# A change to a kernel

A Trainium2 kernel in Tile for eight cores. Each change is traced through the code before it is run; then its result is given, and at the end why.

## The inputs

From the reference program:

~~~python
D_MODEL = 1024
BATCH = 1
SEQ = 128
DEPTH = 1
DEC_BATCH = 1
DEC_SEQ = 512
PAST_LEN = 128
GRID_W = 64
N_HEADS = 6
HEAD_DIM = 64
V_DIM = 2 * HEAD_DIM
ATTN_QK_WIDTH = N_HEADS * 2 * HEAD_DIM
ATTN_V_WIDTH = N_HEADS * V_DIM
N_FOURIER_GROUPS = 4
FOURIER_GROUP_DIM = 64
FOURIER_WIDTH = N_FOURIER_GROUPS * FOURIER_GROUP_DIM
IN_WIDTH = 2 * ATTN_QK_WIDTH + ATTN_V_WIDTH + FOURIER_WIDTH + 2 * D_MODEL
N_EXPERTS = 16
CAPACITY_FACTOR = 2
D_FF = 2816
ROPE_THETA = 10000.0
Q_BLOCK = 128
EPS = 1e-6
SUBLN_EPS = 1e-5
N_MOD = 6
kernel_name = 'hybrid_diffusion_diffattn_fnet_ec'
_drawn_inputs = setup_float32
def setup_float32(seed: int = 0) -> dict:
    key = jax.random.key(0)
    ks = jax.random.split(key, 32)
    f32 = jnp.float32
    nrm = lambda k, shape, s: jax.random.normal(k, shape, f32) * s
    return {
        'x_prompt': nrm(ks[0], (BATCH, SEQ, D_MODEL), 1.0),
        'x_sample': nrm(ks[1], (DEC_BATCH, DEC_SEQ, D_MODEL), 1.0),
        'c': nrm(ks[2], (DEC_BATCH, D_MODEL), 1.0),
        'cache_k': nrm(ks[3], (DEC_BATCH, DEPTH, N_HEADS, PAST_LEN, 2 * HEAD_DIM), 1.0),
        'cache_v': nrm(ks[4], (DEC_BATCH, DEPTH, N_HEADS, PAST_LEN, V_DIM), 1.0),
        'c_ctx': nrm(ks[5], (D_MODEL,), 1.0),
        'w_mod': nrm(ks[6], (DEPTH, D_MODEL, N_MOD * D_MODEL), 0.5 * D_MODEL ** -0.5),
        'b_mod': nrm(ks[7], (DEPTH, N_MOD * D_MODEL), 0.02),
        'g_pre_mix': 1.0 + nrm(ks[8], (DEPTH, D_MODEL), 0.02),
        'g_post_mix': 1.0 + nrm(ks[9], (DEPTH, D_MODEL), 0.02),
        'g_pre_ffn': 1.0 + nrm(ks[10], (DEPTH, D_MODEL), 0.02),
        'g_post_ffn': 1.0 + nrm(ks[11], (DEPTH, D_MODEL), 0.02),
        'w_in': nrm(ks[12], (DEPTH, D_MODEL, IN_WIDTH), D_MODEL ** -0.5),
        'lam_q1': nrm(ks[13], (DEPTH, HEAD_DIM), 0.1),
        'lam_k1': nrm(ks[14], (DEPTH, HEAD_DIM), 0.1),
        'lam_q2': nrm(ks[15], (DEPTH, HEAD_DIM), 0.1),
        'lam_k2': nrm(ks[16], (DEPTH, HEAD_DIM), 0.1),
        'g_subln': 1.0 + nrm(ks[17], (DEPTH, V_DIM), 0.02),
        'w_proj_attn': nrm(ks[18], (DEPTH, ATTN_V_WIDTH, D_MODEL), ATTN_V_WIDTH ** -0.5),
        'w_proj_fourier': nrm(ks[19], (DEPTH, FOURIER_WIDTH, D_MODEL), FOURIER_WIDTH ** -0.5),
        'w_out': nrm(ks[20], (DEPTH, D_MODEL, D_MODEL), D_MODEL ** -0.5),
        'w_router': nrm(ks[21], (DEPTH, D_MODEL, N_EXPERTS), D_MODEL ** -0.5),
        'w_gate': nrm(ks[22], (DEPTH, N_EXPERTS, D_MODEL, D_FF), D_MODEL ** -0.5),
        'w_up': nrm(ks[23], (DEPTH, N_EXPERTS, D_MODEL, D_FF), D_MODEL ** -0.5),
        'w_down': nrm(ks[24], (DEPTH, N_EXPERTS, D_FF, D_MODEL), D_FF ** -0.5),
    }
def setup_float32(seed=0):
    import zlib
    import numpy as np
    out = dict(_drawn_inputs(seed))
    spreads = {}
    factors = {'g_post_ffn': 8.0, 'lam_k1': 2.902, 'lam_k2': 2.874, 'g_subln': 3.295}
    for name, (base, spread) in spreads.items():
        noise = np.random.default_rng([zlib.crc32(name.encode()), seed]).standard_normal(out[name].shape)
        drawn = base * np.exp(spread * noise) if base else spread * noise
        out[name] = __import__('jax').numpy.asarray(drawn.astype(out[name].dtype))
    for name, factor in factors.items():
        out[name] = (out[name] * factor).astype(out[name].dtype)
    return out
def setup_inputs():
    return {k: jnp.asarray(v).astype(jnp.bfloat16) for k, v in setup_float32(0).items()}
~~~

## The kernel

This version passes the check below. Parts that the changes do not touch are left out, as marked.

~~~python
import numpy as np
import concourse.bass as bass
from concourse import mybir
C8 = ("core_a", "core_b", "hbm")
F32 = mybir.dt.float32
BF = mybir.dt.bfloat16
ACT = mybir.ActivationFunctionType
ALU = mybir.AluOpType
AX = mybir.AxisListType
GROUPS = [list(range(8))]
NF = 2816
def input_shard_spec():
    e = (None, C8, None, None)
    return {"w_gate": e, "w_up": e, "w_down": e, "w_mod": (None, None, C8), "b_mod": (None, C8)}
def _tables():
# ... lines 16 to 18 left out
    ident = np.eye(128)
    swap = np.zeros((128, 128))
    for dst in range(128):
        i = dst % 32
        if i < 16:
            swap[dst + 16, dst] = -1.0
        else:
            swap[dst - 16, dst] = 1.0
# ... lines 27 to 32 left out
    consta = np.concatenate([ident, swap, i2, np.cos(ar), np.sin(ar)], 1).astype(np.float32)
# ... lines 34 to 46 left out
    return consta, constb, msk
def kernel(tc, ins, outs):
    nc = tc.nc
    V, S, G, T, SY = nc.vector, nc.scalar, nc.gpsimd, nc.tensor, nc.sync
    consta, constb, msk = _tables()
    d_ca = nc.inline_tensor(consta, name="consta")
    d_cb = nc.inline_tensor(constb, name="constb")
    d_msk = nc.inline_tensor(msk, name="mskt")
    pid = SY.partition_id()
    head = pid % 6
    def mm(out, lhsT, rhs, start, stop):
        return T.matmul(out, lhsT, rhs, start=start, stop=stop, skip_group_check=True)
    def hl(hi, lo, src, eng=None):
        S.copy(hi, src)
        V.tensor_tensor(lo, src, hi, ALU.subtract)
    wg, wu, wd = ins["w_gate"], ins["w_up"], ins["w_down"]
    last_w = []
    def wdma(out, in_):
        i = SY.dma_start(out=out, in_=in_)
        if len(last_w) >= 3:
            tc.add_manual_dep(
                i.ins, last_w[-3].ins.name, mybir.DependencyInfo(mybir.DependencyClass.Sync, mybir.DependencyReason.DATA), reason="pace"
# ... lines 69 to 71 left out
    import contextlib
    st = contextlib.ExitStack()
    with st:
        keep = st.enter_context(tc.sbuf_pool(name="keep", bufs=1))
        psum = st.enter_context(tc.psum_pool(name="psum", bufs=1))
        big = st.enter_context(tc.sbuf_pool(name="big", bufs=1))
        KB = 1024
        class Zone:
            def __init__(self, lo, hi):
                self.pos, self.hi = int((lo - 26) * KB), int((hi - 26) * KB)
            def tile(self, shape, dt, name, bufs=1):
                n = int(np.prod(shape[1:])) * (4 if dt == F32 else 2)
                n = (n + 31) // 32 * 32
                off = self.pos
                self.pos += n * bufs
                assert self.pos <= self.hi, (name, self.pos, self.hi)
                if bufs == 1:
                    return big.tile(shape, dt, name=name, offset=off)
                return lambda i: big.tile(shape, dt, name=f"{name}{i}", offset=off + (i % bufs) * n)
        nbank = [0]
        def bank(name, dt=F32, b=None):
            if b is None:
                b = nbank[0] % 8
                nbank[0] += 1
            return psum.tile([128, 512 if dt == F32 else 1024], dt, name=name, tag=f"ps{b}")
# ... lines 97 to 126 left out
        ident = keep.tile([128, 128], F32, name="identf")
        i2 = keep.tile([128, 64], F32, name="i2")
        idb = keep.tile([128, 128], BF, name="idb")
        ones = keep.tile([128, 128], F32, name="ones")
# ... lines 131 to 133 left out
        iota = keep.tile([128, 64], F32, name="iota")
        msks = keep.tile([128, 2], F32, name="msks")
        vT = keep.tile([128, 64], F32, name="vT")
        mall = keep.tile([128, 48, 2], F32, name="mall")
        a1x = keep.tile([128, 8, 80], F32, name="a1x")
        a2x = keep.tile([128, 8, 80], F32, name="a2x")
        g2x = keep.tile([128, 8, 80], F32, name="g2x")
        s2x = keep.tile([128, 8, 80], F32, name="s2x")
        xTo = keep.tile([128, 8, 80], F32, name="xTo")
        epsb = keep.tile([128, 1], F32, name="epsb")
# ... lines 144 to 150 stand in the diff
        att = Zone(99, 131)
        four = Zone(131, 171)
        wpo = Zone(171, 203)
        gpay = mix.tile([128, 8, 2, 80], F32, name="gpay")
        grec = mix.tile([128, 8, 2, 80], F32, name="grec")
        opay = mix.tile([128, 8, 2, 80], BF, name="opay")
        orec = mix.tile([128, 8, 2, 80], BF, name="orec")
# ... lines 158 to 169 stand in the diff
        SY.dma_start(out=xt[:, 2:4], in_=xsrc[:, 2:4])
        SY.dma_start(out=xt[:, 4], in_=ins["x_prompt"][0])
        G.memset(idb[:], 0.0)
        G.affine_select(idb[:], idb[:], [[-1, 128]], ALU.not_equal, 1.0, base=0, channel_multiplier=1)
        vrow = keep.tile([48, 128], BF, name="vrow")
        G.memset(vrow[:], 0.0)
        G.dma_start(out=vrow[32:38, :], in_=ins["b_mod"][0].rearrange("(k p) -> k p", p=128))
        for j, nm in enumerate(["g_pre_mix", "g_post_mix", "g_pre_ffn", "g_post_ffn"]):
# ... lines 178 to 203 stand in the diff
        V.tensor_tensor(mv[:, :, 2:4], cev, mv[:, :, 0:2], ALU.subtract)
        pm = bank("pm", F32, 0)
        for k in range(8):
            for c in range(6):
                mm(pm[:, c * 4:c * 4 + 4], wm[:, k, c * 128:(c + 1) * 128], mv[:, k, :], k == 0 and c == 0, k == 7)
        pv2 = bank("pv2", BF, 1)
        T.transpose(pv2[:, 0:48], vrow[:], idb[0:48, 0:48])
        V.tensor_copy(vT[:, 0:48], pv2[:, 0:48])
        ms = keep.tile([128, 6, 4], F32, name="ms")
# ... lines 213 to 219 stand in the diff
            )
            cc.wait_inc(cc.sems[0], 16, acquire=[mall[:]])
        def after(i, dep):
            tc.add_manual_dep(
                i.ins, dep.ins.name, mybir.DependencyInfo(mybir.DependencyClass.Sync, mybir.DependencyReason.DATA), reason="pace"
# ... lines 225 to 230 stand in the diff
        ck = mix.tile([128, 128], BF, name="ck")
        SY.dma_start(out=ck[:], in_=ins["cache_k"][0, 0, bass.ds(head, 1)].rearrange("o t d -> (o t) d"))
        vhi = att.tile([128, 6, 128], BF, name="vhi")
        vlo = att.tile([128, 6, 128], BF, name="vlo")
        cb = four.tile([128, 2, 1792], BF, name="cb")
        SY.dma_start(out=cb[:], in_=d_cb[:, :].rearrange("p (a f) -> p a f", a=2))
        lamr = mix.tile([128, 4, 64], BF, name="lamr")
        for j, nm in enumerate(["lam_q1", "lam_k1", "lam_q2", "lam_k2"]):
            G.dma_start(out=lamr[:, j, :], in_=ins[nm][0:1, :].broadcast_to([128, 64]))
        wpa = wpo.tile([128, 6, 1024], BF, name="wpa")
        wpf = wpo.tile([128, 2, 1024], BF, name="wpf")
        wo = wpo.tile([128, 8, 1024], BF, name="wo")
        SY.dma_start(out=wpa[:], in_=ins["w_proj_attn"][0].rearrange("(k p) f -> p k f", p=128))
        SY.dma_start(out=wpf[:], in_=ins["w_proj_fourier"][0].rearrange("(k p) f -> p k f", p=128))
        SY.dma_start(out=wo[:], in_=ins["w_out"][0].rearrange("(k p) f -> p k f", p=128))
        xo = mix.tile([80, 1024], BF, name="xo")
        SY.dma_start(out=xo[0:64], in_=ins["x_sample"][0, bass.ds(pid * 64, 64)])
        SY.dma_start(out=xo[64:80], in_=ins["x_prompt"][0, bass.ds(pid * 16, 16)])
        SY.dma_start(out=wr[:], in_=ins["w_router"][0].rearrange("(k p) e -> p k e", p=128))
# ... lines 250 to 252 left out
            return mall[:, 8 * i:8 * i + 8, :]
        def gv(j):
            return vT[:, 8 * j:8 * j + 8]
        ss = keep.tile([128, 5], F32, name="ss")
        junk = xpool.tile([128, 1024], BF, name="junk")
        xT = hpool.tile([128, 8, 640], BF, name="xT")
        for i in range(5):
            pb = bank("pxt", BF, 4 + i % 4)
            for k in range(8):
# ... lines 262 to 280 stand in the diff
        shm = keep.tile([128, 8, 2, 2], BF, name="shm")
        V.tensor_copy(shm[:, :, :, 0], mod(0))
        V.tensor_tensor(shm[:, :, :, 1], mod(0), shm[:, :, :, 0], ALU.subtract)
        hhi = hpool.tile([128, 8, 640], BF, name="hhi")
        hlo = hpool.tile([128, 8, 640], BF, name="hlo")
        for k in range(8):
            for s, sl in ((0, slice(0, 512)), (1, slice(512, 640))):
# ... lines 288 to 294 stand in the diff
                f = k == 0 and hx is hhi
                l = k == 7 and hx is hlo
                mm(bq[:], win[:, 0, k], hx[:, k, 0:512], f, l)
                mm(bp[:, 0:128], win[:, 0, k], hx[:, k, 512:640], f, l)
                if hx is hhi:
                    mm(bsh[:, 0:4], win[:, 0, k], shm[:, k].rearrange("p s h -> p (s h)"), f, k == 7)
                mm(bk[:], win[:, 1, k], hx[:, k, 0:512], f, l)
# ... lines 302 to 325 stand in the diff
        klo = att.tile([128, 768], BF, name="klo")
# ... lines 327 to 347 stand in the diff
        G.tensor_copy(vhi[:, 1:6], vf[:])
        G.tensor_tensor(vlo[:, 1:6], vf[:], vhi[:, 1:6], ALU.subtract)
        lt = mix.tile([128, 2, 64], F32, name="lt")
        V.tensor_tensor(lt[:], lamr[:, 0::2], lamr[:, 1::2], ALU.mult)
        V.reduce_sum(lam[:, 0:2], lt[:], axis=AX.X)
        S.activation(lam[:, 0:2], lam[:, 0:2], ACT.Exp)
        V.tensor_tensor(lam[:, 2:3], lam[:, 1:2], lam[:, 0:1], ALU.subtract)
# ... lines 355 to 365 stand in the diff
                    mm(b0[:], win[:, 3 + j, k], hx[:, k, 0:512], f, l)
# ... lines 367 to 380 stand in the diff
        alf = att.tile([128, 640], BF, name="al", bufs=2)
        sqf = att.tile([128, 128], F32, name="sq", bufs=2)
        on = att.tile([128, 5, 128], F32, name="on")
        bxs = [bank("bx0", F32, 4), bank("bx1", F32, 5)]
        st_ = {}
        def att_a(qi):
            q0 = qi * 128
            qs = slice(q0, q0 + 128)
            pr = qi == 4
# ... lines 390 to 393 left out
            bs = [bank("bs", F32, 2 * (qi % 2)), bank("bs", F32, 2 * (qi % 2) + 1)]
            if pr:
                for c in range(2):
                    rr = slice(64 * c, 64 * c + 64)
                    o = bs[c][:, 0:128]
                    mm(o, qhi[rr, qs], khi[rr, 640:768], True, False)
                    mm(o, qlo[rr, qs], khi[rr, 640:768], False, False)
                    mm(o, qhi[rr, qs], klo[rr, 640:768], False, True)
                    V.reduce_max(mx[:, c:c + 1], o, axis=AX.X)
                V.tensor_scalar(mx[:, 4:6], mx[:, 0:2], -0.125, None, ALU.mult)
                for c in range(2):
                    S.activation(p[:, c, 0:128], bs[c][:, 0:128], ACT.Exp, scale=0.125, bias=mx[:, 4 + c:5 + c], accum_out=mx[:, 8 + c:9 + c])
            else:
                for c in range(2):
                    rr = slice(64 * c, 64 * c + 64)
                    b = bs[c]
                    mm(b[:], qhi[rr, qs], khi[rr, 128:640], True, False)
                    mm(b[:], qlo[rr, qs], khi[rr, 128:640], False, False)
                    mm(b[:], qhi[rr, qs], klo[rr, 128:640], False, True)
                    o = bxs[c][:, qs]
                    mm(o, qhi[rr, qs], khi[rr, 0:128], True, False)
                    mm(o, qlo[rr, qs], khi[rr, 0:128], False, True)
                    V.reduce_max(mx[:, c:c + 1], b[:], axis=AX.X)
                    V.reduce_max(mx[:, 2 + c:3 + c], o, axis=AX.X)
                V.tensor_tensor(mx[:, 4:6], mx[:, 0:2], mx[:, 2:4], ALU.max)
                V.tensor_scalar(mx[:, 4:6], mx[:, 4:6], -0.125, None, ALU.mult)
                for c in range(2):
                    S.activation(p[:, c, 0:128], bxs[c][:, qs], ACT.Exp, scale=0.125, bias=mx[:, 4 + c:5 + c], accum_out=mx[:, 8 + c:9 + c])
                    S.activation(p[:, c, 128:640], bs[c][:], ACT.Exp, scale=0.125, bias=mx[:, 4 + c:5 + c], accum_out=mx[:, 10 + c:11 + c])
                V.tensor_tensor(mx[:, 8:10], mx[:, 8:10], mx[:, 10:12], ALU.add)
            V.reciprocal(mx[:, 10:12], mx[:, 8:10])
            V.scalar_tensor_tensor(mx[:, 9:10], mx[:, 11:12], lam[:, 2:3], mx[:, 8:9], ALU.mult, ALU.mult)
            V.scalar_tensor_tensor(p[:, 0, 0:nk], p[:, 1, 0:nk], mx[:, 9:10], p[:, 0, 0:nk], ALU.mult, ALU.add)
        def att_b(qi):
            pr = qi == 4
            nk = 128 if pr else 640
            p, mx = st_[qi]
# ... lines 431 to 437 stand in the diff
            hl(ah[:, 0:n4], al[:, 0:n4], pt[:, 0:n4])
            if nt == 5:
                T.transpose(po[:, 128:256], p[:, 0, 512:640], ident[:])
                hl(ah[:, 512:640], al[:, 512:640], po[:, 128:256])
            seq = []
            for t in range(nt):
                vt = 5 if pr else t
                a = slice(t * 128, (t + 1) * 128)
                seq.append((ah[:, a], vhi[:, vt]))
                seq.append((al[:, a], vhi[:, vt]))
                if vt > 0:
                    seq.append((ah[:, a], vlo[:, vt]))
            for n, (l, r) in enumerate(seq):
                mm(po[:, 0:128], l, r, n == 0, n == len(seq) - 1)
            sq = sqf(qi)
            S.activation(sq[:], po[:, 0:128], ACT.Square, scale=mx[:, 10:11], accum_out=mx[:, 0:1])
            G.tensor_scalar(mx[:, 1:2], mx[:, 0:1], 1.0 / 128, 1e-5, ALU.mult, ALU.add)
            G.tensor_tensor(mx[:, 1:2], mx[:, 1:2], nhalf[:, 0:1], ALU.pow)
            V.tensor_scalar(on[:, qi], po[:, 0:128], mx[:, 10:11], mx[:, 1:2], ALU.mult, ALU.mult)
        bt = xz.tile([128, 8, 128], F32, name="bt")
        bh = four.tile([128, 5, 128], BF, name="bh")
        bl = four.tile([128, 5, 128], BF, name="bl")
        def dmm(out, terms):
            seq = []
            for idx, toff, r in terms:
                rh = cb[:, 0, 0:1536].rearrange("p (a t) -> p a t", a=3)[:, toff:toff + 2, r * 128:(r + 1) * 128]
                rl = cb[:, 1, 0:1536].rearrange("p (a t) -> p a t", a=3)[:, toff:toff + 2, r * 128:(r + 1) * 128]
                h_, l_ = (vhi[:, 5], vlo[:, 5]) if idx == 5 else (bh[:, idx], bl[:, idx])
                seq += [(h_, rh), (l_, rh), (h_, rl)]
            for n, (l, rr_) in enumerate(seq):
                mm(out, l, rr_, n == 0, n == len(seq) - 1)
        xh = four.tile([128, 2, 640], BF, name="xh")
        xl = four.tile([128, 2, 640], BF, name="xl")
        fmm = att.tile([128, 640], F32, name="fmm")
        def fft_a():
            G.tensor_tensor(bt[:, 6:8], vf[:, 0:2], vf[:, 2:4], ALU.add)
            G.tensor_tensor(bt[:, 2:4], vf[:, 0:2], vf[:, 2:4], ALU.subtract)
            G.tensor_tensor(bt[:, 0], bt[:, 6], bt[:, 7], ALU.add)
            G.tensor_tensor(bt[:, 1], bt[:, 6], bt[:, 7], ALU.subtract)
# ... lines 477 to 486 stand in the diff
                dstl = xl[:, :, 0:512].rearrange("p a (u r) -> p a r u", r=4)[:, :, r]
            else:
# ... lines 489 to 521 stand in the diff
        G.tensor_copy(kvp[:, 1], vhi[:, 5])
        free_zone(49, 89)
        gsub = keep.tile([128, 1], F32, name="gsub")
        V.tensor_scalar(gsub[:], vT[:, 38:39], 1.0 - (0.8 - 0.6 * float(np.exp(0.0))), msks[:, 0:1], ALU.mult, ALU.mult)
        pay = four.tile([128, 640], F32, name="pay")
        for i0, n in ((0, 4), (4, 1)):
            pt = bank("pot", F32, 6 + i0 // 4)
            for i in range(n):
                T.transpose(pt[:, i * 128:(i + 1) * 128], on[:, i0 + i], ident[:])
            sl = slice(i0 * 128, (i0 + n) * 128)
            V.scalar_tensor_tensor(pay[:, sl], pt[:, 0:n * 128], gsub[:], fmm[:, sl], ALU.mult, ALU.add)
        for sl, d0, w in ((slice(0, 512), 0, 64), (slice(512, 640), 64, 16)):
            hi = opay[:, :, 0, d0:d0 + w]
            lo = opay[:, :, 1, d0:d0 + w]
            hl(hi, lo, pay[:, sl].rearrange("p (s t) -> p s t", s=8))
        with tc.collective(replica_groups=GROUPS, shared_outs=[grec[:], orec[:], kvr[:]], sems=3) as cc:
            cc.remote_dma_broadcast_einops(
                grec[:].rearrange("p s a t -> p s (a t)"), gpay[:].rearrange("p s a t -> p s (a t)"), remote_sem=cc.sems[0], rearrange="R p S f -> S p R f"
            )
            cc.wait_inc(cc.sems[0], 16, acquire=[grec[:]])
# ... lines 542 to 548 left out
            cc.wait_inc(cc.sems[2], 16, acquire=[orec[:]])
        G.memset(bd[:], 0.0)
        G.memset(bd[0:64, 0:64], 1.0)
        G.memset(bd[64:128, 64:128], 1.0)
        G.memset(epsb[:], 1e-6)
        G.memset(win_t[:], 1e-37)
        for hh in range(2):
            G.affine_select(win_t[64 * hh:64 * hh + 64, :], win_t[64 * hh:64 * hh + 64, :], [[1, 960]], ALU.is_ge, 0.0, base=-448, channel_multiplier=-1)
        G.memset(winp[:], 1e-37)
        G.affine_select(winp[:], winp[:], [[1, 128]], ALU.is_ge, 0.0, base=0, channel_multiplier=-1)
# ... lines 559 to 564 stand in the diff
        V.tensor_copy(xTo[:], pxo[:, 0:640].rearrange("p (k t) -> p k t", k=8))
        tb = keep.tile([128, 8, 2, 3], F32, name="tb")
        V.tensor_tensor(tb[:, :, :, 0], mod(2), gv(1).unsqueeze(2).broadcast_to([128, 8, 2]), ALU.mult)
        V.tensor_tensor(tb[:, :, :, 1], mod(5), gv(3).unsqueeze(2).broadcast_to([128, 8, 2]), ALU.mult)
        V.tensor_scalar(tb[:, :, :, 2], mod(4), 1.0, None, ALU.add)
        V.tensor_tensor(tb[:, :, :, 2], tb[:, :, :, 2], gv(2).unsqueeze(2).broadcast_to([128, 8, 2]), ALU.mult)
        for s, sl in ((0, slice(0, 64)), (1, slice(64, 80))):
            w = sl.stop - sl.start
            for dst, src in ((a1x, tb[:, :, s, 0]), (a2x, tb[:, :, s, 1]), (g2x, tb[:, :, s, 2]), (s2x, mod(3)[:, :, s])):
                G.tensor_copy(dst[:, :, sl], src.unsqueeze(2).broadcast_to([128, 8, w]))
        for h in range(6):
            SY.dma_start(out=outs[2][0, 0, h], in_=kvr[:, h, 0])
            SY.dma_start(out=outs[3][0, 0, h], in_=kvr[:, h, 1])
# ... lines 578 to 582 left out
        mgh = tok.tile([128, 8, 80], BF, name="mgh")
        taf = tok.tile([128, 4, 80], F32, name="ta", bufs=1)
        tff = tok.tile([128, 4, 80], F32, name="tf", bufs=1)
        mgl = tok.tile([128, 8, 80], BF, name="mgl")
        for hf in range(2):
            pa, pf = bank("pa"), bank("pfb")
            for d4 in range(4):
                dt_ = hf * 4 + d4
                ds_ = slice(dt_ * 128, dt_ * 128 + 128)
                o = slice(d4 * 80, d4 * 80 + 80)
                for e in range(6):
                    for a in range(2):
                        mm(pa[:, o], wpa[:, e, ds_], orec[:, e, a], e == 0 and a == 0, e == 5 and a == 1)
                for e in range(2):
                    for a in range(2):
# ... lines 598 to 607 stand in the diff
            py = bank("py")
            for e4 in range(4):
                es = slice((hf * 4 + e4) * 128, (hf * 4 + e4 + 1) * 128)
                o = slice(e4 * 80, e4 * 80 + 80)
                for k in range(8):
                    mm(py[:, o], wo[:, k, es], mgh[:, k], k == 0, False)
                    mm(py[:, o], wo[:, k, es], mgl[:, k], False, k == 7)
            h4 = slice(hf * 4, hf * 4 + 4)
            v = py[:, 0:320].rearrange("p (k t) -> p k t", k=4)
            S.activation(ysq[:, h4], v, ACT.Square)
            V.tensor_copy(yT[:, h4], v)
        def norm_rstd(sqt, name):
            b = bank("pn")
            for k in range(8):
                mm(b[:, 0:80], ones[:], sqt[:, k], k == 0, k == 7)
            r = tok.tile([128, 80], F32, name=name)
            S.activation(r[:], b[:, 0:80], ACT.Sqrt, scale=1.0 / 1024, bias=epsb[:])
            V.reciprocal(r[:], r[:])
            return r[:].unsqueeze(1).broadcast_to([128, 8, 80])
        x1 = keep.tile([128, 8, 80], F32, name="x1")
        r1 = norm_rstd(ysq, "r1")
        V.tensor_tensor(yT[:], yT[:], r1, ALU.mult)
        V.tensor_tensor(yT[:], yT[:], a1x[:], ALU.mult)
        V.tensor_tensor(x1[:], xTo[:], yT[:], ALU.add)
# ... lines 632 to 634 left out
        V.tensor_tensor(h2[:], x1[:], r2, ALU.mult)
        V.tensor_tensor(h2[:], h2[:], g2x[:], ALU.mult)
        V.tensor_tensor(h2[:], h2[:], s2x[:], ALU.add)
# ... lines 638 to 642 left out
        pl = bank("pl")
        for k in range(8):
            mm(pl[:, 0:16], h2d[:, k], wrf[:, k], k == 0, k == 7)
        pl2 = bank("pl2")
# ... lines 647 to 650 left out
        for src, np_ in ((pl, 128), (pl2, 16)):
            sm = keep.tile([128, 2], F32, name=f"sm{np_}")
            ex = keep.tile([128, 16], F32, name=f"ex{np_}")
            V.reduce_max(sm[0:np_, 0:1], src[0:np_, 0:16], axis=AX.X, negate=True)
            S.activation(ex[0:np_], src[0:np_, 0:16], ACT.Exp, bias=sm[0:np_, 0:1], accum_out=sm[0:np_, 1:2])
            V.reciprocal(sm[0:np_, 1:2], sm[0:np_, 1:2])
            if np_ == 128:
                ev = ex[:].rearrange("p (s e) -> p s e", e=2)
                V.tensor_scalar(apay[0:64], ev[0:64, :, 0], sm[0:64, 1:2], None, ALU.mult)
                V.tensor_scalar(apay[64:128], ev[64:128, :, 1], sm[64:128, 1:2], None, ALU.mult)
            else:
                V.tensor_scalar(appay[:].rearrange("p s e -> p (s e)"), ex[0:16], sm[0:16, 1:2], None, ALU.mult)
        h2r = tok2.tile([80, 1024], BF, name="h2r")
        for hf in range(2):
            ph = bank("ph")
            for k4 in range(4):
                T.transpose(ph[0:80, k4 * 128:(k4 + 1) * 128], h2[:, hf * 4 + k4], ident[:])
            S.copy(h2r[:, hf * 512:(hf + 1) * 512], ph[0:80, :])
# ... lines 669 to 672 left out
        with tc.collective(replica_groups=GROUPS, shared_outs=[a1[:], apr[:], h2s[:], h2p[:]], sems=4) as cc:
            cc.remote_dma_broadcast_einops(a1[:].unsqueeze(2), apay[:].unsqueeze(2), remote_sem=cc.sems[0], rearrange="R p S f -> S p R f")
# ... lines 675 to 684 left out
        V.tensor_tensor(rd[:], i2[:].unsqueeze(1).broadcast_to([128, 8, 64]), a1[:].unsqueeze(2).broadcast_to([128, 8, 64]), ALU.mult)
        prow = bank("prow")
# ... lines 687 to 689 left out
        for r in range(8):
            V.scalar_tensor_tensor(jk[:], prow[:], a1[:, r:r + 1], win_t[:, 448 - 64 * r:960 - 64 * r], ALU.subtract, ALU.is_ge, accum_out=rank[:, r:r + 1])
        rdp = tok2.tile([128, 2, 128], F32, name="rdp")
        V.tensor_tensor(rdp[:], ident[:].unsqueeze(1).broadcast_to([128, 2, 128]), apr[:].unsqueeze(2).broadcast_to([128, 2, 128]), ALU.mult)
        prp = bank("prp")
        mm(prp[:, 0:256], ones[:], rdp[:].rearrange("p a b -> p (a b)"), True, True)
        rankp = keep.tile([128, 2], F32, name="rankp")
        for e in range(2):
            V.scalar_tensor_tensor(jk[:, 0:128], prp[:, e * 128:(e + 1) * 128], apr[:, e:e + 1], winp[:], ALU.subtract, ALU.is_ge, accum_out=rankp[:, e:e + 1])
        oh = tok2.tile([64, 8, 2, 64], BF, name="oh")
        ohp = tok2.tile([128, 2, 16], BF, name="ohp")
        for e in range(2):
            ps = slice(64 * e, 64 * e + 64)
            V.tensor_tensor(oh[:, :, e], iota[ps].unsqueeze(1).broadcast_to([64, 8, 64]), rank[ps].unsqueeze(2).broadcast_to([64, 8, 64]), ALU.is_equal)
        V.tensor_tensor(ohp[:], iota[:, 0:16].unsqueeze(1).broadcast_to([128, 2, 16]), rankp[:].unsqueeze(2).broadcast_to([128, 2, 16]), ALU.is_equal)
        for hf in range(2):
            pxe = bank("pxe")
            for k4 in range(4):
                ks = slice((hf * 4 + k4) * 128, (hf * 4 + k4 + 1) * 128)
# ... lines 709 to 711 left out
            for e in range(2):
                (S.copy if e else V.tensor_copy)(xe[:, hf * 4:hf * 4 + 4, e, 0:64], pv4[:, :, e])
        pxp = bank("pxp")
# ... lines 715 to 722 left out
        for e in range(2):
            G.tensor_tensor(ohg[:, :, e], oh[:, :, e], a1b[:, e].unsqueeze(2).broadcast_to([64, 8, 64]), ALU.mult)
        ohgp = tok2.tile([128, 2, 16], BF, name="ohgp")
        G.tensor_tensor(ohgp[:], ohp[:], apr[:].unsqueeze(2).broadcast_to([128, 2, 16]), ALU.mult)
        for e in range(2):
            G.memset(pg[e][:], 0.0)
            pt = bank("ptg", BF)
# ... lines 730 to 732 left out
            pt2 = bank("ptg2", BF)
# ... lines 734 to 743 left out
        for e in range(2):
            hid = hidf(e)
            for j0, j1 in groups:
                n = (j1 - j0) * 80
                bg, bu = bank("bg"), bank("bu")
                for b, wch in ((bg, 0), (bu, 1)):
                    for j in range(j0, j1):
                        jj, a = j // 2, j % 2
                        o = slice((j - j0) * 80, (j - j0 + 1) * 80)
# ... lines 753 to 758 left out
                V.tensor_tensor(hid[:, j0:j1].rearrange("p j t -> p (j t)"), sg[:, 0:n], bu[:, 0:n], ALU.mult)
# ... lines 760 to 762 left out
            pd = [bank("pd"), bank("pd")]
# ... lines 764 to 768 left out
            S.copy(ye[e][:, 0:512], pd[0][0:80, :])
# ... lines 770 to 774 left out
        for k in range(8):
            for hf in range(2):
                b = bank("pcb")
                for e in range(2):
                    mm(b[:, 0:320], ye[e][:, k * 128:(k + 1) * 128], pg[e][:, hf * 4:hf * 4 + 4].rearrange("p r t -> p (r t)"), e == 0, e == 1)
                (S.copy if hf else V.tensor_copy)(cp[:, hf * 4:hf * 4 + 4, k], b[:, 0:320].rearrange("p (r t) -> p r t", r=4))
# ... lines 781 to 785 left out
        for hf in range(2):
            b = bank("psm")
            for r in range(8):
                mm(b[:, 0:320], idb[:], cr[:, r, hf * 320:(hf + 1) * 320], r == 0, r == 7)
            h4 = slice(hf * 4, hf * 4 + 4)
            v = b[:, 0:320].rearrange("p (k t) -> p k t", k=4)
            S.activation(y2q[:, h4], v, ACT.Square)
            V.tensor_tensor(y2[:, h4], v, a2x[:, h4], ALU.mult)
        b = bank("pn2")
        for k in range(8):
            mm(b[:, 0:80], ones[:], y2q[:, k], k == 0, k == 7)
        r3 = fp.tile([128, 80], F32, name="r3")
        S.activation(r3[:], b[:, 0:80], ACT.Sqrt, scale=1.0 / 1024, bias=epsb[:])
        V.reciprocal(r3[:], r3[:])
        V.tensor_tensor(y2[:], y2[:], r3[:].unsqueeze(1).broadcast_to([128, 8, 80]), ALU.mult)
        V.tensor_tensor(y2[:], y2[:], x1[:], ALU.add)
        fr = fp.tile([80, 1024], BF, name="fr")
        for hf in range(2):
            ph = bank("phf")
            for k4 in range(4):
                T.transpose(ph[0:80, k4 * 128:(k4 + 1) * 128], y2[:, hf * 4 + k4], ident[:])
            (S.copy if hf else V.tensor_copy)(fr[:, hf * 512:(hf + 1) * 512], ph[0:80, :])
# ... lines 808 to 811 left out
        SY.dma_start(out=outs[1][0].rearrange("(r p) d -> p r d", r=8), in_=fin[0:64])
        S.dma_start(out=outs[0][0].rearrange("(r p) d -> p r d", r=8), in_=fin[64:80])
~~~

## The check

Each version is built for the chip and then run in the instruction-level simulator with its race detector on. The run must end, and the outputs must be finite and agree with the reference within bounds. A version can fail by a data race, a semaphore race, a deadlock, NaN or inf, wrong values, a read of memory that it has not written, or a refusal by the build. The simulator fills memory that was never written with NaN and refuses most reads of bytes that still belong to an earlier tile. Tile gives a tile its slot at its first write; tiles of one tag take their slots in the order in which the code first writes them, while other ready work may be reordered; a deadlock over slots is found when the kernel is built.

## Change 1, to the kernel above

~~~diff
--- before.py
+++ after.py
@@ -144,7 +144,7 @@
         wr = keep.tile([128, 8, 16], BF, name="wr")
         wrf = keep.tile([128, 8, 16], F32, name="wrf")
         lam = keep.tile([128, 4], F32, name="lam")
-        nhalf = keep.tile([128, 8], F32, name="nhalf")
+        nhalf = keep.tile([128, 10], F32, name="nhalf")
         mix = Zone(26, 49)
         hpool = Zone(49, 89)
         xpool = Zone(99, 131)
@@ -158,12 +158,12 @@
         kvp = mix.tile([128, 2, 128], BF, name="kvp")
         kvr = mix.tile([128, 8, 2, 128], BF, name="kvr")
         vrc = keep.tile([16, 128], BF, name="vrc")
-        S.dma_start(out=vrc[0:8, :], in_=ins["c"][0].rearrange("(k p) -> k p", p=128))
-        S.dma_start(out=vrc[8:16, :], in_=ins["c_ctx"].rearrange("(k p) -> k p", p=128))
+        SY.dma_start(out=vrc[0:8, :], in_=ins["c"][0].rearrange("(k p) -> k p", p=128))
+        SY.dma_start(out=vrc[8:16, :], in_=ins["c_ctx"].rearrange("(k p) -> k p", p=128))
         wm = xpool.tile([128, 8, 768], BF, name="wm")
         wmsrc = ins["w_mod"][0].rearrange("(k p) f -> p k f", p=128)
         for kh in range(2):
-            SY.dma_start(out=wm[:, 4 * kh:4 * kh + 4], in_=wmsrc[:, 4 * kh:4 * kh + 4])
+            S.dma_start(out=wm[:, 4 * kh:4 * kh + 4], in_=wmsrc[:, 4 * kh:4 * kh + 4])
         xt = xpool.tile([128, 5, 1024], BF, name="xt")
         xsrc = ins["x_sample"][0].rearrange("(i p) d -> p i d", p=128)
         SY.dma_start(out=xt[:, 0:2], in_=xsrc[:, 0:2])
@@ -178,26 +178,23 @@
             G.dma_start(out=vrow[8 * j:8 * j + 8, :], in_=ins[nm][0].rearrange("(k p) -> k p", p=128))
         G.dma_start(out=vrow[38:39, :], in_=ins["g_subln"][0:1, :])
         G.memset(ones[:], 1.0)
-        G.memset(nhalf[:], -0.5)
+        G.memset(nhalf[:, 0:5], -0.5)
+        G.memset(nhalf[:, 5:10], 0.5)
         G.tensor_copy(ident[:], idb[:])
-        ca = four.tile([128, consta.shape[1]], F32, name="ca")
-        SY.dma_start(out=ca[:], in_=d_ca[:, :])
-        swap = ca[:, 128:256]
-        rCf, rSf = ca[:, 320:832], ca[:, 832:1344]
         win = hpool.tile([128, 5, 8, 128], BF, name="win")
         winsrc = ins["w_in"][0].rearrange("(k p) f -> p k f", p=128)
         def win_load(j, base):
             return SY.dma_start(out=win[:, j], in_=winsrc[:, :, bass.ds(pid * 128 + base, 128)])
         win_load(0, 0)
+        man_st = contextlib.ExitStack()
+        man_st.enter_context(tc.manual_schedule(engines={mybir.EngineType.PE}))
         pv = bank("pv", BF, 1)
         T.transpose(pv[:, 0:16], vrc[:], idb[0:16, 0:16])
         cnd = keep.tile([128, 16], F32, name="cnd")
         V.tensor_copy(cnd[:], pv[:, 0:16])
         ce = keep.tile([128, 16], F32, name="ce")
-        S.activation(ce[:], cnd[:], ACT.Exp, scale=-1.0)
-        V.tensor_scalar(ce[:], ce[:], 1.0, None, ALU.add)
-        V.reciprocal(ce[:], ce[:])
-        V.tensor_tensor(ce[:], ce[:], cnd[:], ALU.mult)
+        S.activation(ce[:], cnd[:], ACT.Tanh, scale=0.5)
+        V.scalar_tensor_tensor(ce[:], ce[:], 1.0, cnd[:], ALU.add, ALU.mult)
         mv = keep.tile([128, 8, 4], BF, name="mv")
         cev = ce[:].rearrange("p (s k) -> p k s", s=2)
         V.tensor_copy(mv[:, :, 0:2], cev)
@@ -213,7 +210,7 @@
         mloc = keep.tile([128, 6, 2], F32, name="mloc")
         V.tensor_copy(ms[:], pm[:, 0:24].rearrange("p (c s) -> p c s", s=4))
         V.tensor_tensor(mloc[:], ms[:, :, 0:2], ms[:, :, 2:4], ALU.add)
-        mready = V.tensor_tensor(mloc[:], mloc[:], vT[:, 32:38].unsqueeze(2).broadcast_to([128, 6, 2]), ALU.add)
+        mready = V.scalar_tensor_tensor(mloc[:], mloc[:], 0.5, vT[:, 32:38].unsqueeze(2).broadcast_to([128, 6, 2]), ALU.mult, ALU.add)
         with tc.collective(replica_groups=GROUPS, shared_outs=[mall[:]], sems=1) as cc:
             cc.remote_dma_broadcast_einops(
                 mall[:].rearrange("p (r c) s -> p r (c s)", r=8), mloc[:].rearrange("p c s -> p (c s)"), remote_sem=cc.sems[0], repeat="R p f -> S p R f"
@@ -225,6 +222,10 @@
             )
         after(win_load(1, 768), mready)
         win_load(2, 1536)
+        ca = four.tile([128, consta.shape[1]], F32, name="ca")
+        SY.dma_start(out=ca[:], in_=d_ca[:, :])
+        swap = ca[:, 128:256]
+        rCf, rSf = ca[:, 320:832], ca[:, 832:1344]
         win_load(3, 2560)
         win_load(4, 3584)
         SY.dma_start(out=msks[:], in_=d_msk[bass.ds(pid, 1)].rearrange("o p t -> (o p) t"))
@@ -262,19 +263,30 @@
                 T.transpose(pb[:, k * 128:(k + 1) * 128], xt[:, i, k * 128:(k + 1) * 128], idb[:])
             V.tensor_copy(xT[:, :, i * 128:(i + 1) * 128], pb[:].rearrange("p (a b) -> p a b", a=8))
             S.activation(junk[:], xt[:, i], ACT.Square, accum_out=ss[:, i:i + 1])
-        rst = keep.tile([128, 5], F32, name="rst")
-        G.tensor_scalar(ss[:], ss[:], 1.0 / 1024, 1e-6, ALU.mult, ALU.add)
-        G.tensor_tensor(rst[:], ss[:], nhalf[:, 0:5], ALU.pow)
+        rst = keep.tile([128, 10], F32, name="rst")
         rd5 = xpool.tile([128, 5, 128], F32, name="rd5")
-        V.tensor_tensor(rd5[:], ident[:].unsqueeze(1).broadcast_to([128, 5, 128]), rst[:].unsqueeze(2).broadcast_to([128, 5, 128]), ALU.mult)
+        rd6 = xpool.tile([128, 5, 128], F32, name="rd6")
         rstb = four.tile([128, 640], F32, name="rstb")
-        b0, b1 = bank("brs0", F32, 2), bank("brs1", F32, 3)
-        mm(b0[:], ones[:], rd5[:, 0:4].rearrange("p a b -> p (a b)"), True, True)
-        mm(b1[:, 0:128], ones[:], rd5[:, 4], True, True)
-        S.copy(rstb[:, 0:512], b0[:])
-        S.copy(rstb[:, 512:640], b1[:, 0:128])
         stdr = four.tile([2, 640], F32, name="stdr")
-        V.reciprocal(stdr[:], rstb[0:2, :])
+        def rows():
+            G.tensor_scalar(rst[:, 0:5], ss[:], 1.0 / 1024, 1e-6, ALU.mult, ALU.add)
+            G.tensor_copy(rst[:, 5:10], rst[:, 0:5])
+            G.tensor_tensor(rst[:], rst[:], nhalf[:], ALU.pow)
+            idv = ident[:].unsqueeze(1).broadcast_to([128, 5, 128])
+            G.tensor_tensor(rd5[:], idv, rst[:, 0:5].unsqueeze(2).broadcast_to([128, 5, 128]), ALU.mult)
+            G.tensor_tensor(rd6[:], idv, rst[:, 5:10].unsqueeze(2).broadcast_to([128, 5, 128]), ALU.mult)
+        def rows_mm():
+            b0, b1 = bank("brs0", F32, 2), bank("brs1", F32, 5)
+            mm(b0[:], ones[:], rd5[:, 0:4].rearrange("p a b -> p (a b)"), True, True)
+            mm(b1[:, 0:128], ones[:], rd5[:, 4], True, True)
+            b2 = bank("brs2", F32, 6)
+            mm(b2[0:2, :], ones[:, 0:2], rd6[:, 0:4].rearrange("p a b -> p (a b)"), True, True)
+            mm(b1[0:2, 128:256], ones[:, 0:2], rd6[:, 4], True, True)
+            S.copy(rstb[:, 0:512], b0[:])
+            S.copy(rstb[:, 512:640], b1[:, 0:128])
+            S.copy(stdr[:, 0:512], b2[0:2, :])
+            S.copy(stdr[:, 512:640], b1[0:2, 128:256])
+        rows()
         gs1 = keep.tile([128, 8, 2], F32, name="gs1")
         V.tensor_scalar(gs1[:], mod(1), 1.0, None, ALU.add)
         V.tensor_tensor(gs1[:], gs1[:], gv(0).unsqueeze(2).broadcast_to([128, 8, 2]), ALU.mult)
@@ -288,7 +300,7 @@
                 g_ = gs1[:, k, s:s + 1]
                 S.activation(hhi[:, k, sl], xT[:, k, sl], ACT.Copy, scale=g_)
                 V.scalar_tensor_tensor(hlo[:, k, sl], xT[:, k, sl], g_, hhi[:, k, sl], ALU.mult, ALU.subtract)
-        bq, bk, bv, bp = bank("bq", F32, 0), bank("bk", F32, 1), bank("bv", F32, 2), bank("bp", F32, 3)
+        bq, bk, bp = bank("bq", F32, 0), bank("bk", F32, 1), bank("bp", F32, 3)
         bsh = bank("bsh", F32, 4)
         for k in range(8):
             for hx in (hhi, hlo):
@@ -302,24 +314,10 @@
                 mm(bp[:, 128:256], win[:, 1, k], hx[:, k, 512:640], False, l)
                 if hx is hhi:
                     mm(bsh[:, 4:8], win[:, 1, k], shm[:, k].rearrange("p s h -> p (s h)"), False, k == 7)
-        bsv = bank("bsv", F32, 5)
-        for s in range(2):
-            for k in range(8):
-                mm(bsv[0:2, s * 128:(s + 1) * 128], shm[:, k, s], win[:, 2, k], k == 0, k == 7)
-        swv = four.tile([2, 256], F32, name="swv")
-        S.copy(swv[:], bsv[0:2, 0:256])
-        for k in range(8):
-            for hx in (hhi, hlo):
-                f = k == 0 and hx is hhi
-                for i in range(4):
-                    mm(bv[:, i * 128:(i + 1) * 128], hx[:, k, i * 128:(i + 1) * 128], win[:, 2, k], f and i == 0, False)
-                mm(bp[:, 256:384], hx[:, k, 512:640], win[:, 2, k], f, False)
-        for i in range(4):
-            mm(bv[:, i * 128:(i + 1) * 128], stdr[:, i * 128:(i + 1) * 128], swv[:, 0:128], False, True)
-        mm(bp[:, 256:384], stdr[:, 512:640], swv[:, 128:256], False, True)
-        SY.dma_start(out=vhi[:, 0, :], in_=ins["cache_v"][0, 0, bass.ds(head, 1)].rearrange("o t d -> (o t) d"))
+            if k == 2:
+                rows_mm()
+        bv = bank("bv", F32, 2)
         zb = keep.tile([128, 4, 2], F32, name="zb")
-        V.reduce_sum(zb[:, 0:2], bsh[:, 0:8].rearrange("p (j s h) -> p j s h", j=2, s=2), axis=AX.X)
         qhi = att.tile([128, 640], BF, name="qhi")
         qlo = att.tile([128, 640], BF, name="qlo")
         khi = att.tile([128, 768], BF, name="khi")
@@ -327,21 +325,50 @@
         vf = four.tile([128, 5, 128], F32, name="vf")
         zff = four.tile([128, 640], F32, name="zf", bufs=2)
         t2f = four.tile([128, 512], F32, name="t2", bufs=2)
+        zts = [zff(0), zff(1)]
+        swv = four.tile([2, 256], F32, name="swv")
+        V.reduce_sum(zb[:, 0:2], bsh[:, 0:8].rearrange("p (j s h) -> p j s h", j=2, s=2), axis=AX.X)
+        for j, src in enumerate((bq, bk)):
+            zf = zts[j]
+            V.tensor_tensor(zf[:, 0:512], src[:], rstb[:, 0:512], ALU.mult)
+            S.activation(zf[:, 0:512], zf[:, 0:512], ACT.Identity, bias=zb[:, j, 0:1])
+        def vmm(k):
+            for hx in (hhi, hlo):
+                f = k == 0 and hx is hhi
+                for i in range(4):
+                    mm(bv[:, i * 128:(i + 1) * 128], hx[:, k, i * 128:(i + 1) * 128], win[:, 2, k], f and i == 0, False)
+                mm(bp[:, 256:384], hx[:, k, 512:640], win[:, 2, k], False, False)
+        def rope(j):
+            pofs, hi_, lo_, o = ((0, qhi, qlo, 0), (128, khi, klo, 128))[j]
+            zf, t2 = zts[j], t2f(j)
+            sw = bank("sw", F32, 6 + j)
+            mm(sw[:], swap, zf[:, 0:512], True, True)
+            G.tensor_tensor(zf[:, 0:512], zf[:, 0:512], rCf, ALU.mult)
+            V.tensor_tensor(zf[:, 512:640], bp[:, pofs:pofs + 128], rstb[:, 512:640], ALU.mult)
+            S.activation(zf[:, 512:640], zf[:, 512:640], ACT.Identity, bias=zb[:, j, 1:2])
+            V.tensor_tensor(t2[:], sw[:], rSf, ALU.mult)
+            V.tensor_tensor(zf[:, 0:512], zf[:, 0:512], t2[:], ALU.add)
+            hl(hi_[:, o:o + 640], lo_[:, o:o + 640], zf[:])
+        for k in range(3):
+            vmm(k)
+        rope(0)
+        for k in range(3, 5):
+            vmm(k)
+        rope(1)
+        bsv = bank("bsv", F32, 5)
+        for s in range(2):
+            for k in range(8):
+                mm(bsv[0:2, s * 128:(s + 1) * 128], shm[:, k, s], win[:, 2, k], k == 0, k == 7)
+        S.copy(swv[:], bsv[0:2, 0:256])
+        for k in range(5, 8):
+            vmm(k)
+        for i in range(4):
+            mm(bv[:, i * 128:(i + 1) * 128], stdr[:, i * 128:(i + 1) * 128], swv[:, 0:128], False, True)
+        mm(bp[:, 256:384], stdr[:, 512:640], swv[:, 128:256], False, True)
+        SY.dma_start(out=vhi[:, 0, :], in_=ins["cache_v"][0, 0, bass.ds(head, 1)].rearrange("o t d -> (o t) d"))
         pc = bank("pc", BF, 5)
         T.transpose(pc[:, 0:128], ck[:], idb[:])
         V.tensor_copy(khi[:, 0:128], pc[:, 0:128])
-        for j, (src, pofs, hi_, lo_, o) in enumerate(((bq, 0, qhi, qlo, 0), (bk, 128, khi, klo, 128))):
-            zf, t2 = zff(j), t2f(j)
-            V.tensor_tensor(zf[:, 0:512], src[:], rstb[:, 0:512], ALU.mult)
-            S.activation(zf[:, 0:512], zf[:, 0:512], ACT.Identity, bias=zb[:, j, 0:1])
-            sw = bank("sw", F32, 6 + j)
-            mm(sw[:], swap, zf[:, 0:512], True, True)
-            V.tensor_tensor(zf[:, 512:640], bp[:, pofs:pofs + 128], rstb[:, 512:640], ALU.mult)
-            S.activation(zf[:, 512:640], zf[:, 512:640], ACT.Identity, bias=zb[:, j, 1:2])
-            G.tensor_tensor(zf[:, 0:512], zf[:, 0:512], rCf, ALU.mult)
-            V.tensor_tensor(t2[:], sw[:], rSf, ALU.mult)
-            V.tensor_tensor(zf[:, 0:512], zf[:, 0:512], t2[:], ALU.add)
-            hl(hi_[:, o:o + 640], lo_[:, o:o + 640], zf[:])
         for i in range(4):
             S.activation(vf[:, i], bv[:, i * 128:(i + 1) * 128], ACT.Copy, scale=rst[:, i:i + 1])
         S.activation(vf[:, 4], bp[:, 256:384], ACT.Copy, scale=rst[:, 4:5])
@@ -355,11 +382,12 @@
         V.tensor_scalar(lam[:, 2:3], lam[:, 2:3], -(0.8 - 0.6 * float(np.exp(0.0))), None, ALU.add)
         xz = Zone(59, 69)
         gef = xz.tile([128, 640], F32, name="ge", bufs=2)
-        def gate(j, ba, bb):
-            ge = gef(j)
-            b0 = bank("bg0", F32, ba)
-            b1 = bank("bg1", F32, bb)
-            for k in range(8):
+        gb = {}
+        def gate_mm(j, ba, bb, k0, k1):
+            if k0 == 0:
+                gb[j] = bank("bg0", F32, ba), bank("bg1", F32, bb)
+            b0, b1 = gb[j]
+            for k in range(k0, k1):
                 for hx in (hhi, hlo):
                     f = k == 0 and hx is hhi
                     l = k == 7 and hx is hlo
@@ -367,14 +395,15 @@
                     mm(b1[:, 0:128], win[:, 3 + j, k], hx[:, k, 512:640], f, l)
                     if hx is hhi:
                         mm(b1[:, 128:132], win[:, 3 + j, k], shm[:, k].rearrange("p s h -> p (s h)"), False, k == 7)
-            V.reduce_sum(zb[:, 2 + j], b1[:, 128:132].rearrange("p (s h) -> p s h", s=2), axis=AX.X, negate=True)
+        def gate_fin(j):
+            ge = gef(j)
+            b0, b1 = gb[j]
+            V.reduce_sum(zb[:, 2 + j], b1[:, 128:132].rearrange("p (s h) -> p s h", s=2), axis=AX.X)
+            V.tensor_scalar(zb[:, 2 + j], zb[:, 2 + j], 0.5, None, ALU.mult)
             V.tensor_tensor(ge[:, 0:512], b0[:], rstb[:, 0:512], ALU.mult)
             V.tensor_tensor(ge[:, 512:640], b1[:, 0:128], rstb[:, 512:640], ALU.mult)
-            S.activation(ge[:, 0:512], ge[:, 0:512], ACT.Exp, scale=-1.0, bias=zb[:, 2 + j, 0:1])
-            S.activation(ge[:, 512:640], ge[:, 512:640], ACT.Exp, scale=-1.0, bias=zb[:, 2 + j, 1:2])
-            G.tensor_scalar(ge[:], ge[:], 1.0, None, ALU.add)
-            V.reciprocal(gpay[:, :, j, 0:64], ge[:, 0:512].rearrange("p (s t) -> p s t", s=8))
-            V.reciprocal(gpay[:, :, j, 64:80], ge[:, 512:640].rearrange("p (s t) -> p s t", s=8))
+            S.activation(gpay[:, :, j, 0:64], ge[:, 0:512].rearrange("p (s t) -> p s t", s=8), ACT.Tanh, scale=0.5, bias=zb[:, 2 + j, 0:1])
+            S.activation(gpay[:, :, j, 64:80], ge[:, 512:640].rearrange("p (s t) -> p s t", s=8), ACT.Tanh, scale=0.5, bias=zb[:, 2 + j, 1:2])
         pfn = att.tile([128, 2, 640], F32, name="p", bufs=2)
         mxf = att.tile([128, 12], F32, name="mx", bufs=2)
         ahf = att.tile([128, 640], BF, name="ah", bufs=2)
@@ -431,7 +460,7 @@
             ah, al = ahf(qi), alf(qi)
             nt = nk // 128
             pt = bank("pt", F32, 6)
-            po = bank("po", F32, 7)
+            po = misc
             for t in range(min(nt, 4)):
                 T.transpose(pt[:, t * 128:(t + 1) * 128], p[:, 0, t * 128:(t + 1) * 128], ident[:])
             n4 = min(nt, 4) * 128
@@ -477,10 +506,9 @@
             G.tensor_tensor(bt[:, 4], vf[:, 3], vf[:, 1], ALU.subtract)
             G.tensor_copy(bh[:], bt[:, 0:5])
             G.tensor_tensor(bl[:], bt[:, 0:5], bh[:], ALU.subtract)
-        def fft_b(r, b):
+        def fft_b(r):
             terms = [[(0, 0, 0)], [(2, 0, 1), (4, 1, 1)], [(1, 0, 2)], [(2, 0, 3), (3, 1, 3)], [(5, 0, 0)]][r]
-            pb = bank("pf", F32, b)
-            o = pb[:, 0:256].rearrange("p (a u) -> p a u", a=2)
+            o = misc[:, 256:512].rearrange("p (a u) -> p a u", a=2)
             dmm(o, terms)
             if r < 4:
                 dsth = xh[:, :, 0:512].rearrange("p a (u r) -> p a r u", r=4)[:, :, r]
@@ -489,33 +517,42 @@
                 dsth, dstl = xh[:, :, 512:640], xl[:, :, 512:640]
             S.activation(dsth, o, ACT.Copy, scale=2.0 if r == 4 else 1.0)
             V.scalar_tensor_tensor(dstl, o, 2.0 if r == 4 else 1.0, dsth, ALU.mult, ALU.subtract)
-        def fft_c(sl, b):
-            pb = bank("pfm", F32, b)
-            n = sl.stop - sl.start
+        def fft_c(t0, n):
+            o = misc[:, 256:256 + n]
+            sl = slice(t0, t0 + n)
             seq = []
             for a in range(2):
                 cs = slice(1536 + a * 128, 1536 + a * 128 + 128)
                 seq += [(cb[:, 0, cs], xh[:, a, sl]), (cb[:, 1, cs], xh[:, a, sl]), (cb[:, 0, cs], xl[:, a, sl])]
             for m, (l, r) in enumerate(seq):
-                mm(pb[:, 0:n], l, r, m == 0, m == 5)
-            S.activation(fmm[:, sl], pb[:, 0:n], ACT.Copy, scale=msks[:, 1:2])
-        gate(0, 6, 7)
+                mm(o, l, r, m == 0, m == 5)
+            S.activation(fmm[:, sl], o, ACT.Copy, scale=msks[:, 1:2])
         fft_a()
         att_a(0)
+        gate_mm(0, 6, 7, 0, 4)
         att_a(1)
+        gate_mm(0, 6, 7, 4, 8)
+        gate_fin(0)
+        misc = bank("misc", F32, 7)
         att_b(0)
         att_a(2)
+        fft_b(0)
+        fft_b(1)
         att_b(1)
+        fft_b(2)
         att_a(3)
+        fft_b(3)
+        fft_b(4)
         att_b(2)
         att_a(4)
-        gate(1, 4, 5)
+        fft_c(0, 256)
+        gate_mm(1, 4, 5, 0, 4)
+        fft_c(256, 256)
         att_b(3)
-        for r in range(5):
-            fft_b(r, [2, 3, 0, 1, 2][r])
+        fft_c(512, 128)
+        gate_mm(1, 4, 5, 4, 8)
         att_b(4)
-        fft_c(slice(0, 512), 3)
-        fft_c(slice(512, 640), 0)
+        gate_fin(1)
         pk = bank("pk", BF, 1)
         T.transpose(pk[:, 0:128], khi[:, 640:768], idb[:])
         S.copy(kvp[:, 0], pk[:, 0:128])
@@ -559,6 +596,7 @@
         G.iota(iota[:], [[1, 64]], base=0, channel_multiplier=0, allow_small_or_imprecise_dtypes=True)
         G.tensor_copy(wrf[:], wr[:])
         G.tensor_copy(i2[:], ca[:, 256:320])
+        man_st.close()
         pxo = bank("pxo", BF)
         for k in range(8):
             T.transpose(pxo[:, k * 80:(k + 1) * 80], xo[:, k * 128:(k + 1) * 128], idb[0:80, 0:80])
@@ -598,10 +636,11 @@
                         mm(pf[:, o], wpf[:, e, ds_], orec[:, 6 + e, a], e == 0 and a == 0, e == 1 and a == 1)
             ta, tf = taf, tff
             h4 = slice(hf * 4, hf * 4 + 4)
-            V.tensor_tensor(ta[:], pa[:, 0:320].rearrange("p (k t) -> p k t", k=4), grec[:, h4, 0], ALU.mult)
-            V.tensor_tensor(tf[:], pf[:, 0:320].rearrange("p (k t) -> p k t", k=4), grec[:, h4, 1], ALU.mult)
+            V.scalar_tensor_tensor(ta[:], grec[:, h4, 0], 1.0, pa[:, 0:320].rearrange("p (k t) -> p k t", k=4), ALU.add, ALU.mult)
+            V.scalar_tensor_tensor(tf[:], grec[:, h4, 1], 1.0, pf[:, 0:320].rearrange("p (k t) -> p k t", k=4), ALU.add, ALU.mult)
             V.tensor_tensor(ta[:], ta[:], tf[:], ALU.add)
-            hl(mgh[:, h4], mgl[:, h4], ta[:])
+            S.activation(mgh[:, h4], ta[:], ACT.Copy, scale=0.5)
+            V.scalar_tensor_tensor(mgl[:, h4], ta[:], 0.5, mgh[:, h4], ALU.mult, ALU.subtract)
         yT = tok.tile([128, 8, 80], F32, name="yT")
         ysq = tok.tile([128, 8, 80], F32, name="ysq")
         for hf in range(2):
~~~

### Trace

**Step 1. Hunks.**
- `nhalf` grows to 10 columns.
- `vrc` loads move to `SY` and `wm` loads to `S`. The `ca` load moves after `win_load(2, 1536)`.
- `nhalf` holds -0.5 then 0.5. The conditioning uses Tanh, and a 0.5 enters `mready`.
- `manual_schedule` opens for PE before the first transpose and closes before `pxo`.
- `rst` becomes [128,10], `rd6` is new in `xpool`, and `rows()` / `rows_mm()` use banks 2, 5, 6.
- `rows_mm()` runs after k==2. `bv`, `bsv` and `swv` move later, and V matmuls become `vmm`, interleaved with `rope`.
- `gate` splits into `gate_mm` and `gate_fin`, with Tanh.
- `po` and the fft outputs share `misc` in bank 7. The gate and fft calls move among the attention calls.
- The receiving side uses `grec` + 1 and a factor 0.5.

**Step 2. Is the Tanh algebra right?** silu(c) = 0.5·c·(1+tanh(c/2)). `ce` holds (tanh(c/2)+1)·c, twice silu. `mv` splits it into high and low parts, `pm` is linear in it, and `mready` computes `mloc`·0.5 + `vT`, so the bias stays unhalved. For the gate, `zb` is now the plain sum times 0.5 and `ge` is unscaled, so `ACT.Tanh, scale=0.5, bias=zb` gives tanh((z+b)/2). The receiver forms (`grec`+1)·`pa`, sums both branches, then `scale=0.5` for `mgh` and `ta*0.5 - mgh` for `mgl`. Both halves carry the factor, and the old `negate=True` disappears with the old negative exponent. Values match. Each new `scalar_tensor_tensor` has one PSUM tensor input (`pa` or `pf`), and the Trainium skill's PSUM page allows VectorE at most one.

**Step 3. Who writes `rst` and `stdr`?** G writes `rst[:, 0:5]` from `ss`, copies it to `5:10`, then raises all ten columns to `nhalf`, fully written by two memsets. Columns 0:5 are the inverse root and 5:10 the root. `rd6` is identity times the root, and `ones[:, 0:2]` sums over partitions, so `b2[0:2]` holds the deviations of tokens 0..511 on two rows and `b1[0:2, 128:256]` those of 512..639. Four S copies fill `rstb` and `stdr` completely. `nhalf[:, 0:1]` in `att_b` is still -0.5. `vf` uses `rst` columns 0..4. No unwritten read.

**Step 4. Does `rd6` fit?** `xpool`: `wm` 12288 + `xt` 10240 + `junk` 2048 + `rd5` 2560 + `rd6` 2560 = 29696, against 32768. It lies at 27136..29696, under `on` and `fmm` of `att`. Those are first written in `att_b(0)` and `fft_c`, long after `rows_mm` read `rd6`, and PE order places `rows_mm` earlier. No tile first written before `rows_mm` needs those bytes. In `four`, `ca` is still requested before `cb`, and the remaining tiles are only permuted. `keep` grows by tens of bytes.

**Step 5. PSUM tags around `rows_mm`.** Bank 2 goes `brs0`, then `bv`; `bv` is requested and first written after the k loop. Bank 5: `pxt` i=1, `brs1`, `bsv`, `pc`, `bx1`, `bg1` of gate 1. Bank 6: `pxt` i=2, `brs2`, `sw` 0, `bg0`, the `pt` tiles, `pot`. Bank 7: `pxt` i=3, `sw` 1, `bg1` of gate 0, `misc`, `pot`. At k==2 the open groups are in banks 0, 1, 3, 4, which `rows_mm` does not touch. Its second start in bank 5 clears bits of quadrant 0 after `b1[:, 0:128]` was written in a single matmul, so nothing more is added there.

**Step 6. Does dropping `f` for `bp[:, 256:384]` leave stale bits?** The first start in `bp` is `mm(bp[:, 0:128], ..., f, l)` at k=0. By the Trainium skill's PSUM page it clears the whole bank on all written quadrants. Columns 256:384 are next touched by `vmm(0)` with start False, which finds clear bits and overwrites. Trip k=0 low part adds; k=4 adds after `rope(0)` has read columns 0:128; k=7 and the `stdr` matmul close it. `bsh` starts in bank 4, not here. In `bv`, only i==0 of the first k=0 round starts; i=1..3 find clear bits. The question closes without loss of a partial sum.

**Step 7. Is anything read before it is made in `rope`?** `zts` slots 0 and 1 are distinct. V multiplies `bq`, `bk` by `rstb`, S adds `zb`, reduced from finished `bsh`. `rope(j)` runs the swap matmul on `zf` before G overwrites `zf` with the `rCf` product; Tile orders that write behind the PE read. `swap` and `rCf` name `ca` after its load. `swv` is copied from `bsv` before the final matmuls. `khi[:, 0:128]` comes from `pc` afterwards, before any attention.

**Step 8. Does fixed PE order meet a slot cycle?** Attention order: a0, gate k 0..3, a1, gate k 4..7, fin, b0, a2, b1, a3, b2, a4, b3, b4. `p` has two slots: a2 needs b0 done, a3 needs b1, a4 needs b2; each precedes. `bs` of a2 reuses banks 0, 1 after a0's exponentials, which need no later PE work. `pt` of b0 waits for `bg0`, read by `gate_fin(0)` before it. `misc` waits for `bg1`, read there too. Gate 1 takes banks 4, 5 after a3, the last user of `bxs`; a4 does not use them. Final `pot` in 6 and 7 follow b4. No wait points forward in PE order.

**Step 9. Can groups in `misc` clear one another?** `po` uses columns 0:128 and a transpose 128:256, fft uses 256:512. Each start clears bits of the whole bank. In `att_b` the 128:256 transpose precedes the `seq` group, and each `dmm` and `fft_c` group is issued whole. PE order is pinned, so no group is open when another starts, and data is not cleared. Reads by S and V against PE writes are same-tile, which Tile serialises by bank.

**Step 10. fft and gate order.** `fft_a` precedes all; `fft_b` 0..4 run before `fft_c(0, 256)`. r=0..3 fill interleaved columns 0..511, r=4 fills 512:640. `fft_c` covers 0:256, 256:512, 512:640, widths within `misc[:, 256:512]`. Gate 1's k 4..7 continue in banks 4, 5, which nothing between them writes. `ge` and `bt` overlay `xT` (5120 + 4096 of 10240 bytes), whose last reads make `hlo`, on which the gate matmuls depend.

**Step 11. DMA queue moves.** `vrc` and `xt` on SY precede the load paced on `mready`; `mready` needs only `wm` (on S), `vrc` and `vrow`. `ca` behind the paced load is first needed in `rope`. No cycle.

**Step 12. Weighing.** No fault emerged. The riskiest access is the start-less write to `bp[:, 256:384]`, closed by `mm(bp[:, 0:128], ..., f, l)` at k=0. Remaining doubt lies with the behaviour of `manual_schedule` around the collectives and with left-out lines. The forecast is a pass.

Verdict before the run: it passes the check (chance of passing: 86 in 100).

### Result

The version passed the check.

## Why change 1 passed

A near version failed with a data race:

~~~text
concourse.bass_interp.WorkerRaceCondition: Worker process crashed during simulation: 1 (exit code 1), 2 (exit code 1), 3 (exit code 1), 4 (exit code 1), 5 (exit code 1), 6 (exit code 1), 7 (exit code 1), 8 (exit code 1)
Worker 1 raised bass_rust.RaceCondition: Single-core race (core 0)
READ(zf0_514) without proper synchronization with prior op WRITE(zf0_478) which is Activation instruction #30, but this READ is only synchronized with Activation instructions through #27.
[cut]
~~~

From that version to this one:

~~~diff
--- before.py
+++ after.py
@@ -326,8 +326,9 @@
         zff = four.tile([128, 640], F32, name="zf", bufs=2)
         t2f = four.tile([128, 512], F32, name="t2", bufs=2)
+        zts = [zff(0), zff(1)]
         swv = four.tile([2, 256], F32, name="swv")
         V.reduce_sum(zb[:, 0:2], bsh[:, 0:8].rearrange("p (j s h) -> p j s h", j=2, s=2), axis=AX.X)
         for j, src in enumerate((bq, bk)):
-            zf = zff(j)
+            zf = zts[j]
             V.tensor_tensor(zf[:, 0:512], src[:], rstb[:, 0:512], ALU.mult)
             S.activation(zf[:, 0:512], zf[:, 0:512], ACT.Identity, bias=zb[:, j, 0:1])
@@ -340,5 +341,5 @@
         def rope(j):
             pofs, hi_, lo_, o = ((0, qhi, qlo, 0), (128, khi, klo, 128))[j]
-            zf, t2 = zff(j), t2f(j)
+            zf, t2 = zts[j], t2f(j)
             sw = bank("sw", F32, 6 + j)
             mm(sw[:], swap, zf[:, 0:512], True, True)
~~~

The place most easily broken is the split of the old q/k loop into a scale-and-bias loop and `rope`. Before the change one `zff(j)` call served the whole body. Now the writes stand in one block and `mm(sw[:], swap, zf[:, 0:512], True, True)` in another, with V matmuls between.

`zts = [zff(0), zff(1)]` calls `big.tile` once per slot, and both blocks index it, so the matmul reads the very tile that V and S wrote and Tile adds the wait on ScalarE.

In the near version both blocks called `zff(j)`. `Zone.tile` returns a lambda that makes a new `big.tile` at the same offset on every call: same bytes, another tile. The message shows this as `zf0_478` written and `zf0_514` read, the read synchronized only through Activation #27 while the write is #30. The message does not name the pair's code lines; likely they are `S.activation(zf[:, 0:512], ..., ACT.Identity, bias=zb[:, j, 0:1])` for j = 0 and that matmul in `rope(0)`.

The deciding rule is that this read of a second tile got no wait on a write made through the first. It comes from the code and the message. The near version on a chip: not run.

The trace in hindsight. The forecast was right. Step 7 decided it: it follows `zf` from V and S into `rope`, but says only "`zts` slots 0 and 1 are distinct"; that both blocks hold one tile object per slot, the point the near version lacked, goes unsaid, and step 12 ranks `bp[:, 256:384]` as riskiest.

Step 2, "Each new `scalar_tensor_tensor` has one PSUM tensor input", is false: five are new on that path (`ce`, `mready`, `ta`, `tf`, `mgl`) plus none in `rows`; only `ta` and `tf` read PSUM. Step 11, "`mready` needs only `wm` (on S), `vrc` and `vrow`", omits `idb`, an operand of both transposes. Neither changes the outcome.

Step 8's use of the `p` slots rests on left-out lines. The pass settles, for the simulator, the doubt about `manual_schedule` and the collectives.

To carry over. When a loop body is split into blocks that share a buffer made by a factory such as `zff`, check that the later block reads the tile object that was written, since a second call at the same offset gives a new tile whose read got no wait here.
